# A change to a kernel

A Trainium2 kernel in raw Bass. Each change is traced through the code before it is run; then its result is given, and at the end why.

## The inputs

From the reference program:

~~~python
D_MODEL = 1024
BATCH = 1
SEQ = 512
DEPTH = 4
N_MIXERS = 3
D_FF = 4 * D_MODEL
Q_BLOCK = 128
ROPE_BASE = 10000.0
EPS = 1e-6
NEG_INF = -1e30
MLA_HEADS = 8
MLA_Q_RANK = 256
MLA_KV_RANK = 128
MLA_NOPE = 128
MLA_ROPE = 64
MLA_V = 128
SB_HEADS = 16
SB_HEAD_DIM = D_MODEL // SB_HEADS
RET_HEADS = 4
RET_KEY_DIM = D_MODEL // RET_HEADS
RET_VAL_DIM = 2 * D_MODEL // RET_HEADS
RET_CHUNK = 128
N_MLA_LAYERS = (DEPTH + 2) // 3
N_SB_LAYERS = (DEPTH + 1) // 3
N_RET_LAYERS = DEPTH // 3
DEPTH_2 = 1
HEAD_DIM = 64
ROPE_DIMS = HEAD_DIM // 4
ROPE_THETA = 500000.0
NORM_EPS = 1e-6
NEG_INF_2 = -1e30
NSA_HEADS = 8
NSA_KV_GROUPS = 2
NSA_Q_PER_KV = NSA_HEADS // NSA_KV_GROUPS
CMP_BLOCK = 32
CMP_STRIDE = 16
CMP_HIDDEN = 256
SLC_BLOCK = 64
SLC_TOPN = 16
FORCE_SCORE = 1e3
WIN = 512
NSA_QBLOCK = 64
DIL_PATTERNS = ((128, 1), (512, 4), (2048, 16))
DIL_GROUPS = len(DIL_PATTERNS)
DIL_HEADS_PER_GROUP = 4
DIL_WIDTH = DIL_HEADS_PER_GROUP * HEAD_DIM
DIL_BLOCK = 128
def setup_inputs(seed=0):
    out = dict(first_inputs(seed))
    for name, value in second_inputs(seed + 1).items():
        if name != "x":
            out[name + "_2"] = value
    return out
def setup_inputs(seed=0):
    import zlib
    import numpy as np
    out = dict(_drawn_inputs(seed))
    spreads = {}
    factors = {'mla_q_norm': 4.087,
     'ret_gn_g': 2.841,
     'norm1_g_2': 5.163,
     'nsa_q_norm_2': 8.0,
     'nsa_k_norm_2': 8.0,
     'cmp_pe_k_2': 8.0,
     'cmp_pe_v_2': 7.553,
     'dil_q_norm_2': 8.0,
     'dil_k_norm_2': 8.0,
     'norm2_g_2': 13.544}
    for name, (base, spread) in spreads.items():
        noise = np.random.default_rng([zlib.crc32(name.encode()), seed]).standard_normal(out[name].shape)
        drawn = base * np.exp(spread * noise) if base else spread * noise
        out[name] = __import__('jax').numpy.asarray(drawn.astype(out[name].dtype))
    for name, factor in factors.items():
        out[name] = (out[name] * factor).astype(out[name].dtype)
    return out
~~~

## The kernel

This version passes the check below. Parts that the changes do not touch are left out, as marked.

~~~python
from collections import Counter, namedtuple
from contextlib import ExitStack
import numpy as np
import concourse.bass as bass
from concourse import mybir
T = 512
D = 1024
P = 128
C = D // P
TB = T // P
FF = 4 * D
LAYERS = 4
# ... lines 13 to 16 left out
AHEAD = 2
# ... lines 18 to 21 left out
NSA_H, NSA_G, HD = 8, 2, 64
N_CMP = (T - 32) // 16 + 1
DIL_G, DIL_H = 3, 4
DILATIONS = (1, 4, 16)
PEER_H, PEER_K, NKEY = 8, 16, 128
E2_PART = 32
PARTS = NKEY // E2_PART
BLOCK = 16
SPARSE = 128
# ... lines 31 to 47 left out
LAST_SLOTS = 4
EARLY_SUMS = C
ADA_PIECES = 6
OUT_NORM = (4, 5)
IN_NORM = (6, 7)
# ... lines 53 to 55 left out
STATS = 2 * UNITS
ARENA = 52
# ... lines 58 to 101 left out
def build(nc, wstream, u_rows, v_rows, ada, ada_first, vecs, mats, phase, x_in, positions, out, stages):
# ... lines 103 to 106 left out
    with ctx:
# ... lines 108 to 117 left out
        tmp = rows[:, ARENA + C + 1, :]
# ... lines 119 to 123 left out
        ones = lasting[:, T:T + P]
# ... lines 125 to 128 left out
        gain = scalars[:, 7 * C:11 * C]
# ... lines 130 to 132 left out
        mean_root, mean_inv = small[:, 24:24 + TB], small[:, 28:28 + TB]
        epsb = sb("epsb", [P, 1])
        eps_weighted = sb("eps_weighted", [P, 1])
        seam = sb("seam", [P, 5 * TB + C])
        x_sum, next_root, next_inv, grown, twice_inv = [seam[:, i * TB:i * TB + TB] for i in range(5)]
# ... lines 138 to 140 left out
        ps = ctx.enter_context(nc.psum_tensor("ps", [P, 8, T], f32))
        ident, rot_mla, rot_nsa, window = (mat[:, i, :] for i in range(4))
        flat = arena[:, :, :].rearrange("p c t -> p (c t)")
        h16 = h[:, :, :].bitcast(f16).rearrange("p c (a t) -> p c a t", a=2)
# ... lines 145 to 148 left out
        arena16 = arena[:, :, :].bitcast(f16).rearrange("p c (a t) -> p c a t", a=2)
        latent16 = arena16[:, 29:32]
        latent_gains = [small[:, 12 + k:13 + k] for k in range(3)]
        def cols(a):
            return slice(a * T // 2, (a + 1) * T // 2)
        def by_half(row):
            return row.rearrange("p (a i c) -> p a i c", a=2, i=2)
        scratch = h[:, :, :].rearrange("p k (i a c) -> p k a i c", i=2, a=2)
        def of_half(row, a):
            return by_half(row) if a is None else by_half(row)[:, a]
        def part(k, a):
            return scratch[:, k] if a is None else scratch[:, k, a]
        def sums_before(split, m, a):
            steps = [(k, None) for k in range(C - split)] + [(k, b) for b in range(2) for k in range(C - split, C)]
            at = steps.index((m, a if m >= C - split else None))
# ... lines 164 to 170 stand in the diff
        ada_early = flat[:, 0:C * ADA_FIRST].rearrange("p (b n) -> p b n", n=ADA_FIRST)
        ada_late = flat[:, 32 * T:32 * T + 2 * ADA_FIRST].rearrange("p (b n) -> p b n", n=ADA_FIRST)
        def v(name, i=0, n=1):
# ... lines 174 to 189 left out
        s_whigh = sem("weights_high")
        s_wlow = sem("weights_low")
        s_hhigh = sem("input_high")
        s_hlow = sem("input_low")
# ... lines 194 to 197 left out
        s_mean = sem("token_means")
        s_mroot = sem("token_roots")
        s_minv = sem("token_inverses")
# ... lines 201 to 206 left out
        s_xfirst = sem("x_updated_first_half")
        s_xsum = sem("input_squares_known")
# ... lines 209 to 217 left out
        s_norms = sem("token_norms_spread")
# ... lines 219 to 224 left out
        s_scaled = sem("scaled")
# ... lines 226 to 414 left out
        twice_ = scalars[:, P // 2:P // 2 + P].bitcast(f16).rearrange("p (b c t o) -> p b c t o", b=2, c=4, o=2)
# ... lines 416 to 431 left out
        def _(sp):
# ... lines 433 to 461 left out
            def late(c):
# ... lines 463 to 466 left out
            for n, (kind, layer) in enumerate(stages):
                end = at + slots_of((kind, layer))
# ... lines 469 to 505 left out
            for m in range(C):
                sp.wait_ge(s_x, C * (x_updates(stages) - 1) + m + 1)
# ... lines 508 to 510 left out
        def _(pool):
            def weights_low(j, loops=0):
                pool.wait_ge(s_whigh, loops + (j + 1))
                nc.gpsimd.tensor_tensor(halves[:, j % RING, 1, :], ring[:, j % RING, :], halves[:, j % RING, 0, :],
                                        ALU.subtract).then_inc(s_wlow, 1)
# ... lines 516 to 518 left out
            nc.gpsimd.memset(ones[:, :], 1.0).then_inc(s_ones, 1)
            nc.gpsimd.memset(epsb[:, :], EPS).then_inc(s_ones, 1)
            nc.gpsimd.memset(eps_weighted[:, :], EPS * W_SCALE ** 2).then_inc(s_ones, 1)
            nc.gpsimd.memset(ones16, 1.0).then_inc(s_ones, 1)
            def lows(lo, hi):
                whole = max(hi - lo, 0) // RING
                if whole:
                    with pool.Fori(0, whole) as i:
                        for j in range(RING):
                            weights_low(lo + j, i * RING)
                for n in range(lo + whole * RING, hi):
                    weights_low(n)
            done, end = 0, 0
            for n, stage in enumerate(stages):
# ... lines 533 to 541 left out
                done = max(done, end + AHEAD)
                if stage[0] == "sb":
                    lows(done, end + 24 + AHEAD)
                    done = end + 24 + AHEAD
                    for unit in range(SB_H // 2 * PAIR):
                        pool.wait_ge(s_logh, unit + 1)
                        pair = stick_log16[:, PAIR * (unit // PAIR % 2) + unit % PAIR]
                        nc.gpsimd.tensor_tensor(pair[:, 1], stick_soft[unit % 4], pair[:, 0], ALU.subtract)\
                            .then_inc(s_logl, 1)
                end += slots_of(stage)
                if stage[0] in ("nsa", "peer"):
                    continue
                if n + 1 in GROWN:
                    def add_half(a, chunks):
                        for k in chunks:
# ... lines 557 to 567 stand in the diff
                    continue
                lows(done, end + AHEAD)
                done = end + AHEAD
# ... lines 571 to 573 left out
            first = n_slots - slots_of(stages[-1]) + 8 + E2_PART + U1_FIRST
            lows(done, first + SPLIT_AHEAD)
# ... lines 576 to 604 left out
        def _(pe):
            seen = Counter()
            def bank():
# ... lines 608 to 628 left out
            def token_means(squares, place, first, last, done=s_mean):
# ... lines 630 to 632 left out
                if last:
                    mm.then_inc(done, 1)
            def token_norms(place, inverse=mean_inv):
                seen["minv"] += 1
                pe.wait_ge(s_minv, seen["minv"])
                for tb in range(TB):
                    mm = nc.tensor.matmul(ps[:, place, tb * P:tb * P + P], inverse[:, tb:tb + 1].to_broadcast([P, P]),
                                          ident, start=True, stop=True)
                mm.then_inc(s_norms, 1)
            def input_means(squares, place):
                for k in range(0, C, 2):
                    if k < 4:
                        wait(s_first_pairs, "first_pairs", 1)
                    else:
                        wait(s_last_pairs, "last_pairs", 1)
                    token_means(squares[:, k, :], place, k == 0, k == C - 2)
# ... lines 649 to 672 stand in the diff
                input_means(squares, places[0])
                token_norms(places[1])
            def output_norm(m):
                if m == C - 1:
                    wait(s_osum, "osum", C - 2)
                    token_means(rinv, OUT_NORM[0], True, False)
                    wait(s_osq, "osq", C)
                    token_means(h[:, m, :], OUT_NORM[0], False, True)
                    token_norms(OUT_NORM[1])
# ... lines 682 to 693 left out
            def split_half(out_, buf, k, act16, a, first, last):
# ... lines 695 to 697 left out
                return nc.tensor.matmul(out_[:, cols(a)], low, act16[:, 0, cols(a)], start=False, stop=last)
            def first_halves():
                banks, places = [], []
                for a in range(2):
                    for s in range(C + LAGS[-1]):
                        if s < C:
                            wait(s_hlow, "hlow", 1)
                        for i in range(FIRST):
# ... lines 706 to 708 left out
                            if a + k == 0:
                                banks.append(bank())
                                places.append(slot())
# ... lines 712 to 723 stand in the diff
                places = []
                for i in range(split):
                    b = bank()
# ... lines 727 to 731 left out
                for i in range(split):
                    b = bank()
                    for k, act16 in enumerate(inputs):
                        at = (i * len(inputs) + k) // 8
                        mm = split_half(b, places[at], k % 8, act16, 1, k == 0, k == len(inputs) - 1)
                        if k % 8 == 7:
                            mm.then_inc(s_used, 1)
# ... lines 739 to 746 stand in the diff
                    return
                banks, places = [bank() for _ in range(begun_tiles())], [slot() for _ in range(begun_tiles())]
                for k in range(C):
                    wait(s_hlow, "hlow", 1)
                    for b, w in zip(banks, places):
                        mm = split_tile(b, w, slice(k * P, k * P + P), h16[:, k], k == 0, k == C - 1)
# ... lines 753 to 786 left out
            def row_blocks(rows, places, late):
                pe.wait_ge(s_evac, seen["tile"] - late)
# ... lines 789 to 791 left out
                for i in range(len(rows) + lag + 2):
# ... lines 793 to 802 left out
                    if lag <= i < len(rows) + lag:
# ... lines 804 to 808 left out
                        for sg in r.segs:
# ... lines 810 to 812 left out
                            src = probs(places, i - lag)
# ... lines 814 to 1039 left out
            def pair_rows(pairs, places, fill):
# ... lines 1041 to 1043 left out
                for i in range(n + lag + 1):
# ... lines 1045 to 1055 left out
                    if lag <= i < n + lag:
                        pair = pairs[i - lag]
                        at = 0
                        for s in range(len(pair[0].segs)):
                            for c, row in enumerate(pair):
# ... lines 1061 to 1065 left out
                                src = probs(places, 2 * (i - lag) + c)
# ... lines 1067 to 1094 left out
            def nsa():
# ... lines 1096 to 1152 left out
                inputs = [h16[:, k] for k in range(C)]
                for kind in range(2):
                    for m in range(2):
                        linear(inputs, 1)
                        some_turns(1)
# ... lines 1158 to 1167 stand in the diff
                        some_turns(1)
                        linear(inputs, 1)
                linear(inputs, 1)
                w = ring[:, slot(), :]
                b = bank()
                pe.wait_ge(s_evac, compressed)
                for g in range(NSA_G):
                    for m in range(2):
                        mm = nc.tensor.matmul(b[64 * g:64 * g + 64, 0:N_CMP], w[:, 64 * m:64 * m + 64],
                                              cmp_h[:, 2 * m + g, 0:N_CMP], start=(m == 0), stop=(m == 1))
                mm.then_inc(s_tile, 1)
                b = bank()
                for g in range(NSA_G):
# ... lines 1181 to 1369 left out
        def _(act):
# ... lines 1371 to 1374 left out
            def weights_scale(n, loops=0, slots=0):
                at = seen["used"] + n
                act.wait_ge(s_slot[at % RING], loops * (16 * slots // RING) + 16 * (at // RING + 1))
                nc.scalar.activation(ring[:, at % RING, :], ring[:, at % RING, :], ACT.Copy,
                                     scale=W_SCALE).then_inc(s_wscaled, 1)
            def weights_high(n, loops=0, slots=0):
                weights_scale(n, loops, slots)
                weights_half(n, loops, slots)
            def weights_half(n, loops=0, slots=0):
                at = seen["used"] + n
                act.wait_ge(s_wscaled, loops * slots + (at + 1))
                nc.scalar.activation(halves[:, at % RING, 0, :], ring[:, at % RING, :], ACT.Copy).then_inc(s_whigh, 1)
# ... lines 1387 to 1398 stand in the diff
                feed(seen["used"] + AHEAD)
                act.wait_ge(s_used, seen["used"])
# ... lines 1401 to 1412 left out
            def weighted(dst, slots=0, scale=1.0, func=ACT.Copy):
                b = tile(slots)
                nc.scalar.activation(dst, b, func, scale=scale / W_SCALE).then_inc(s_evac, 1)
            def copy(dst, slots=0, scale=1.0, func=ACT.Copy, n=T):
                b = tile(slots)
                nc.scalar.activation(dst, b[:, 0:n], func, scale=scale).then_inc(s_evac, 1)
            def square(dst, src):
                nc.scalar.activation(dst, src, ACT.Square).then_inc(s_sq, 1)
                seen["sq"] += 1
            def rms(dst, features, n=T):
# ... lines 1423 to 1432 stand in the diff
                    act.wait_ge(s_x, updates - C + k + 1)
                nc.scalar.activation(squares[:, k, :], x[:, k, :], ACT.Square).then_inc(s_xsq, 1)
            def split_input(shift, squares=h, place=IN_NORM[0], first=0, begun=False):
                if seen["x"] // C in GROWN:
                    return
                if not begun:
                    for k in range(first, C):
                        x_square(k, squares, seen["x"])
                    mean_roots(place)
                for k in range(C):
                    act.wait_ge(s_scaled, seen["scaled"] + k + 1)
                    if shift is not None:
                        nc.scalar.activation(h16[:, k, 0], y[:, k, :], ACT.Identity,
                                             bias=mod[:, shift + k:shift + k + 1]).then_inc(s_hhigh, 1)
                    else:
                        nc.scalar.activation(h16[:, k, 0], y[:, k, :], ACT.Copy).then_inc(s_hhigh, 1)
                seen["scaled"] += C
            def out_part(split, k, a, b):
                src = of_half(b, a)
                toks = slice(0, T) if a is None else cols(a)
# ... lines 1453 to 1462 left out
                if a != 1:
                    nc.scalar.activation(y[:, k, toks], b[:, toks], ACT.Copy, scale=1.0 / W_SCALE).then_inc(s_evac, 1)
            def seam(kind):
                split = TAIL[kind]
                stage = seen["x"] // C
                shift = {"ffn": 3 * C, "nsa": None}.get(stages[stage + 1][0], 0)
                last, each = seen["used"], LAST_SLOTS // split
                new = last + LAST_SLOTS
                feed(new)
# ... lines 1472 to 1479 left out
                def scale_next(i):
                    weights_scale(new + i - seen["used"])
                def halve_next(i):
# ... lines 1483 to 1505 stand in the diff
                next_roots(0)
                halve_next(1)
                second(1)
                scale_next(2)
                highs(0, range(0, 1))
                halve_next(2)
                second(2)
                highs(0, range(1, 3))
# ... lines 1514 to 1525 stand in the diff
                seen["early"] = 1
            def out_tile(k, b):
# ... lines 1528 to 1530 left out
                nc.scalar.activation(y[:, k, :], b, ACT.Copy, scale=1.0 / W_SCALE).then_inc(s_evac, 1)
            def output(slots=1, late=False, kind=None):
# ... lines 1533 to 1538 left out
                for k in range(C):
                    out_tile(k, tile(slots))
                    if late and k == 6:
                        b = tile()
                        nc.scalar.activation(mod[:, 2 * C:6 * C], b[:, 2 * C:6 * C], ACT.Copy).then_inc(s_evac, 1)
# ... lines 1544 to 1549 left out
            def row_blocks(rows, places):
# ... lines 1551 to 1553 left out
                for i in range(len(rows) + lag + 3):
                    if i < len(rows):
# ... lines 1556 to 1559 left out
                        nc.scalar.activation(buf, buf, ACT.Exp, scale=q_neg[:, r.qb:r.qb + 1],
                                             bias=row_bias[:, i % 4:i % 4 + 1],
                                             accum_out=small[:, 4 + i % 4:5 + i % 4]).then_inc(s_prob, 1)
                    if lag <= i < len(rows) + lag:
# ... lines 1564 to 1566 left out
                        for s, sg in enumerate(r.segs):
# ... lines 1568 to 1571 left out
                            nc.scalar.activation(turned(places, i - lag)[s][0:nk, 0:n], ps[0:nk, 3 + g % 3, 0:n],
                                                 ACT.Copy).then_inc(s_ptc, 1)
                            seen["pt"] += 1
                    if i >= lag + 3 and rows[i - lag - 3].dest is not None:
                        r = rows[i - lag - 3]
                        act.wait_ge(s_pv, base_pv + i - lag - 2)
                        nc.scalar.activation(r.dest[:, 0], ps[r.out_lo:r.out_lo + r.out_n, 6 + gi % 2, :],
                                             ACT.Copy).then_inc(s_oh, 1)
# ... lines 1580 to 1583 left out
            def mla():
# ... lines 1585 to 1597 left out
                for root, place, features in ((kv_root, KV_NORM[0], 128), (q_root, Q_MEANS, 256)):
                    seen["latmean"] += 1
                    act.wait_ge(s_latmean, seen["latmean"])
                    nc.scalar.activation(root, ps[:, place, 0:TB], ACT.Sqrt, scale=1.0 / features,
                                         bias=eps_weighted[:, 0:1]).then_inc(s_latroot, 1)
# ... lines 1603 to 1628 left out
            def ffn(with_ada):
# ... lines 1630 to 1978 left out
        def _(dve):
            seen = Counter()
            def link(ins):
                seen["vd"] += 1
                ins.then_inc(s_vd, 1)
                dve.wait_ge(s_vd, seen["vd"])
# ... lines 1985 to 1987 left out
            def mul(out_, a, b):
                return nc.vector.tensor_tensor(out_, a, b, ALU.mult)
            def add(out_, a, b):
                return nc.vector.tensor_tensor(out_, a, b, ALU.add)
            def scaled(out_, a, factor, b):
                return nc.vector.scalar_tensor_tensor(out=out_, in0=a, scalar=factor, in1=b, op0=ALU.mult,
                                                      op1=ALU.mult)
# ... lines 1995 to 2013 left out
            def ada_step(g, k, base):
# ... lines 2015 to 2018 left out
                else:
                    dve.wait_ge(s_adas, g * C + (base + k))
                    nc.vector.scalar_tensor_tensor(out=dst, in0=ada_w[:, k % 2, :], scalar=cond[:, k:k + 1],
                                                   in1=dst, op0=ALU.mult, op1=ALU.add).then_inc(s_adas, 1)
            def ada_third(third, chunks=range(C)):
                for k in chunks:
                    n = seen["ada"]
                    if third == 0:
                        src = ada_early[:, k, :]
                        dve.wait_ge(s_adae[k], 16)
                    else:
                        src = ada_late[:, k % 2, :]
                        dve.wait_ge(s_adaw[k % 2], 16 * ((n - EARLY_SUMS) // 2 + 1))
                    dst = ada_sum[:, third * ADA_FIRST:(third + 1) * ADA_FIRST]
                    if k == 0:
                        nc.vector.tensor_scalar(dst, src, cond[:, 0:1], None, ALU.mult).then_inc(s_adas, 1)
                    else:
                        dve.wait_ge(s_adas, n)
                        nc.vector.scalar_tensor_tensor(out=dst, in0=src, scalar=cond[:, k:k + 1], in1=dst,
                                                       op0=ALU.mult, op1=ALU.add).then_inc(s_adas, 1)
                    seen["ada"] += 1
            def inverse(buf, n=T):
                link(nc.vector.reciprocal(buf[:, 0:n], buf[:, 0:n]))
            def halve(pair, src, done, last_done):
                nc.vector.tensor_copy(pair[:, 0], src).then_inc(done, 1)
                seen["vd"] += 1
                dve.wait_ge(done, seen["vd"])
                nc.vector.tensor_tensor(pair[:, 1], src, pair[:, 0], ALU.subtract).then_inc(last_done, 1)
            def head_low(r, gi):
                dve.wait_ge(s_oh, seen["group"] + 1)
                nc.vector.tensor_tensor(r.dest[:, 1], ps[r.out_lo:r.out_lo + r.out_n, 6 + gi % 2, :], r.dest[:, 0],
                                        ALU.subtract).then_inc(s_o, 1)
                seen["group"] += 1
            def inverse_roots():
                seen["norms"] += 1
                dve.wait_ge(s_mroot, seen["norms"])
                nc.vector.reciprocal(mean_inv, mean_root).then_inc(s_minv, 1)
            def norms(place, begun=False):
                if not begun:
                    inverse_roots()
                dve.wait_ge(s_norms, seen["norms"])
# ... lines 2060 to 2065 left out
            def seam(which_out, kind):
                split = TAIL[kind]
                each = LAST_SLOTS // split
                which, shift = {"ffn": (2, 3 * C), "nsa": ("norm1", None)}.get(stages[seen["stage"] + 1][0], (0, 0))
                def second(slot):
                    if (slot + 1) % each == 0:
                        out_sums(split, C - split + slot // each, 1, which_out)
                def chunk(a, k):
# ... lines 2074 to 2103 stand in the diff
                for m in range(C - split, C):
                    out_sums(split, m, 0, which_out)
                grow(0)
                next_inverse(0)
                second(0)
                for k in range(C + 3):
                    chunk(0, k)
                    if k == 2:
                        second(1)
                    if k == 4:
# ... lines 2114 to 2122 stand in the diff
                seen["osum"] += sums_of(split)
                seen["tile"] += C + split
                for k in range(C + 3):
                    chunk(1, k)
                seen["hhigh"] += C
                seen["out"] += C
                dve.wait_ge(s_hlow, seen["hhigh"])
# ... lines 2130 to 2134 left out
            def split_input(which, shift=None, place=IN_NORM[1], squares=h, begun=False):
# ... lines 2136 to 2141 left out
                inverse_ = norms(place, begun)
                if seen["out"] == C:
                    link(nc.vector.tensor_copy(x_sum, ps[:, IN_NORM[0], 0:TB]))
                for k in range(C + 1):
                    if k < C:
                        g = gain[:, which * C + k:which * C + k + 1] if isinstance(which, int) else v(which, k)
                        scaled(y[:, k, :], x[:, k, :], g, inverse_).then_inc(s_scaled, 1)
                        seen["scaled"] += 1
                    if k:
                        j = k - 1
                        dve.wait_ge(s_scaled, seen["scaled"] - int(k < C))
                        dve.wait_ge(s_hhigh, seen["hhigh"] + k)
                        if shift is None:
                            nc.vector.tensor_tensor(h16[:, j, 1], y[:, j, :], h16[:, j, 0], ALU.subtract)\
                                .then_inc(s_hlow, 1)
                        else:
                            nc.vector.scalar_tensor_tensor(out=h16[:, j, 1], in0=y[:, j, :],
                                                           scalar=mod[:, shift + j:shift + j + 1], in1=h16[:, j, 0],
                                                           op0=ALU.add, op1=ALU.subtract).then_inc(s_hlow, 1)
                seen["hhigh"] += C
                dve.wait_ge(s_hlow, seen["hhigh"])
# ... lines 2163 to 2165 left out
            def out_sums(split, m, a, which):
                toks = slice(0, T) if a is None else cols(a)
# ... lines 2168 to 2186 left out
                g = gain[:, which * C + m:which * C + m + 1]
                product = h[:, 4, :] if m == 0 else tmp
                link(nc.vector.scalar_tensor_tensor(out=product[:, toks], in0=y[:, m, toks], scalar=g,
                                                    in1=x[:, m, toks], op0=ALU.mult, op1=ALU.mult))
                if m:
                    so_far = by_half(h[:, 4, :]) if m == 1 else part(7, a)
                    added = add(part(7, a), so_far, of_half(tmp, a))
                    if m == C - 1:
                        added.then_inc(s_bsum, 1)
# ... lines 2196 to 2220 stand in the diff
                        out_sums(TAIL[kind], m, None, which)
                    seam(which, kind)
                    return
                for m in range(1, C - 1):
                    output_sum(m)
                if late:
# ... lines 2227 to 2240 left out
            def finish(which):
                inverse_ = norms(OUT_NORM[1])
# ... lines 2243 to 2250 left out
            def angles(inv, parts=(0, 1)):
# ... lines 2252 to 2255 left out
                for i in parts:
# ... lines 2257 to 2261 left out
                    src = y[:, 0, :]
                    for part in TWO_PI:
                        link(nc.vector.scalar_tensor_tensor(out=r, in0=k, scalar=-part, in1=src, op0=ALU.mult,
                                                            op1=ALU.add))
                        src = r
# ... lines 2267 to 2273 left out
            def row_blocks(rows, places, between):
# ... lines 2275 to 2278 left out
                for i in range(len(rows) + lag + 4):
# ... lines 2280 to 2303 left out
                    if 1 <= i < len(rows) + 1:
# ... lines 2305 to 2307 left out
                        total = small[:, 4 + (i - 1) % 4:5 + (i - 1) % 4]
# ... lines 2309 to 2490 left out
            def pair_rows(pairs, places):
# ... lines 2492 to 2494 left out
                for i in range(n + lag + 3):
# ... lines 2496 to 2518 left out
                    if i >= lag + 3 and pairs[i - lag - 3][0].dest is not None:
                        row = pairs[i - lag - 3][0]
                        dve.wait_ge(s_oh, seen["group"] + 1)
                        nc.vector.tensor_tensor(row.dest[:, 1], ps[:, 5 + row.group % 2, :], row.dest[:, 0],
                                                ALU.subtract).then_inc(s_o, 1)
                        seen["group"] += 1
                    if 1 <= i < n + 1:
                        for c, row in enumerate(pairs[i - 1]):
                            rw = 2 * (i - 1) + c
                            buf = probs(places, rw)[:, 0:sum(sg.keys for sg in row.segs)]
                            total = small[:, 8 + rw % 8:9 + rw % 8]
# ... lines 2530 to 2534 left out
                            nc.vector.tensor_scalar(buf, buf, inv, 1.0 if row.gate is None else row.gate,
                                                    ALU.mult, ALU.mult).then_inc(s_normed, 1)
                seen["row"] += 2 * n
            def nsa():
                base = seen["used"]
                every = v("nsa_q", 0, 10)
                nc.vector.tensor_scalar(every, every, 1.0 / W_SCALE, None, ALU.mult).then_inc(s_gains, 1)
                dve.wait_ge(s_gains, 1)
                for name in ("nsa_q", "dil_q"):
                    gain_ = v(name, 0, VEC_WIDTHS[name])
                    nc.vector.tensor_scalar(gain_, gain_, HD ** -0.5, None, ALU.mult).then_inc(s_gains, 1)
                split_input("norm1")
                heads = ident[0:STATS, 0:STATS].rearrange("p (a o) -> p a o", o=1).to_broadcast([STATS, STATS, HD])
# ... lines 2548 to 2550 left out
                tiles(8)
                for kind, name in enumerate(("pe_k", "pe_v")):
# ... lines 2553 to 2559 stand in the diff
                cos, sin = const("nsa", "cos"), const("nsa", "sin")
                def inverse_norms(n):
                    seen["statr"] += 1
                    dve.wait_ge(s_statr, seen["statr"])
                    nc.vector.reciprocal(y[0:STATS, 5, 0:n], y[0:STATS, 4, 0:n]).then_inc(s_rr, 1)
                def roped(u, chunk, cos_, sin_, n):
                    seen["spread"] += 1
                    dve.wait_ge(s_spread, seen["spread"])
                    link(mul(y[:, 6, 0:n], ps[:, 4 + u % 2, 0:n], sin_))
                    link(mul(chunk, chunk, cos_))
                    link(add(chunk, chunk, y[:, 6, 0:n]))
                    mul(chunk, chunk, ps[:, 6 + u % 2, 0:n]).then_inc(s_rope, 1)
# ... lines 2572 to 2584 left out
                for m in range(8):
                    dve.wait_ge(s_sig, 2 * m + 2)
                    for depth, dst, weight in ((4, y[:, m, :], arena[:, 28 + m, :]),
# ... lines 2588 to 2592 left out
                        nc.vector.scalar_tensor_tensor(out=dst, in0=ps[:, seen["tile"] % LIN_BANKS, :],
                                                       scalar=1.0 / W_SCALE, in1=weight, op0=ALU.mult,
                                                       op1=ALU.mult).then_inc(s_evac, 1)
# ... lines 2596 to 2598 left out
                for m in range(C):
                    dve.wait_ge(s_used, base + 60 + m + 1)
                    nc.vector.scalar_tensor_tensor(out=x[:, m, :], in0=ps[:, 4 + m % 4, :], scalar=1.0 / W_SCALE,
                                                   in1=x[:, m, :], op0=ALU.mult, op1=ALU.add).then_inc(s_x, 1)
# ... lines 2603 to 2613 left out
            def experts():
# ... lines 2615 to 2687 left out
                sums, inverse_ = gate_sums, gate_scales
                link(nc.vector.tensor_reduce(out=sums, in_=e, axis=AX.X, op=ALU.add))
                link(nc.vector.reciprocal(inverse_, sums))
                total = inverse_.rearrange("p (h o) -> p h o", o=1).to_broadcast([P, TB * PEER_H, PEER_K])
# ... lines 2692 to 2717 left out
                def one_hots(batch, part):
# ... lines 2719 to 2733 left out
                    for a in range(2):
                        last = nc.vector.tensor_tensor(
# ... lines 2736 to 2881 left out
    kind, layer = stage
# ... lines 2883 to 2998 left out
    for kind in PHASE_WIDTHS:
# ... lines 3000 to 3016 left out
~~~

## The check

Each version is built for the chip and then run in the instruction-level simulator with its race detector on. The run must end, and the outputs must be finite and agree with the reference within bounds. A version can fail by a data race, a semaphore race, a deadlock, NaN or inf, wrong values, a read of memory that it has not written, or a refusal by the build. The simulator fills memory that was never written with NaN and refuses most reads of bytes that still belong to an earlier tile.

## Change 1, to the kernel above

~~~diff
--- before.py
+++ after.py
@@ -164,7 +164,13 @@
             return len([k for k, _ in steps[:at + 1] if 0 < k < C - 1])
         def sums_of(split):
             return C - split - 1 + 2 * (split - 1)
-        MEAN_COLS = (0, TB, 2 * TB)
+        HALF_BANKS = (5, 7)
+        CHUNK_BANKS = (4, 6)
+        half_sums, half_growth, half_products, half_root, half_next_root, half_term, half_total = [
+            [ps[:, bank, 2 * i:2 * i + 2] for bank in HALF_BANKS] for i in range(7)]
+        half_out, half_in = [[ps[:, bank, i * T // 2:(i + 1) * T // 2] for bank in HALF_BANKS] for i in range(2)]
+        def chunk_place(k):
+            return ps[:, CHUNK_BANKS[k % 2], 0:T // 2]
         ada_high = flat[:, 32 * T:32 * T + 3 * D].bitcast(f16)
         ada_low = pc[:, 0:3 * D].bitcast(f16)
         ones16 = same[:, 0:P]
@@ -557,11 +563,10 @@
                             pool.wait_ge(s_normed_out, C * (2 * n - 1) + C * a + k + 1)
                             nc.gpsimd.tensor_tensor(x[:, k, cols(a)], x[:, k, cols(a)], y[:, k, cols(a)], ALU.add)\
                                 .then_inc(s_x if a else s_xfirst, 1)
-                    lows(done, end + 2)
-                    add_half(0, range(0, 4))
-                    weights_low(end + 2)
-                    add_half(0, range(4, 6))
-                    weights_low(end + 3)
+                    lows(done, end + 1)
+                    for i in range(3):
+                        add_half(0, range(2 * i, 2 * i + 2))
+                        weights_low(end + 1 + i)
                     add_half(0, range(6, C))
                     add_half(1, range(C))
                     done = end + FIRST
@@ -649,24 +654,25 @@
             def half_means(a):
                 wait(s_ysum, "ysum", 1)
                 sums = [rinv[:, t * P:t * P + P] for t in (2 * a, 2 * a + 1)]
-                half_mean(a, 0, sums)
+                half_mean(half_sums[a], sums)
                 wait(s_csum, "csum", 1)
-                half_mean(a, 1, [scratch[:, 6, a, i, :] for i in range(2)])
+                half_mean(half_growth[a], [scratch[:, 6, a, i, :] for i in range(2)])
                 wait(s_bsum, "bsum", 1)
-                half_mean(a, 2, [scratch[:, 7, a, i, :] for i in range(2)]).then_inc(s_mean, 1)
-            def half_mean(a, kind, sums):
-                at = MEAN_COLS[kind] + 2 * a
+                half_mean(half_products[a], [scratch[:, 7, a, i, :] for i in range(2)]).then_inc(s_mean, 1)
+            def half_mean(place, sums):
                 for i in range(2):
-                    mm = nc.tensor.matmul(ps[:, OUT_NORM[0], at + i:at + i + 1], sums[i], ones[:, 0:1],
+                    mm = nc.tensor.matmul(place[:, i:i + 1], sums[i], ones[:, 0:1],
                                           start=(i == 0), stop=True, skip_group_check=True)
                 return mm
-            def half_norms(a, place, inverse):
-                seen["minv"] += 1
+            def half_norms(a):
+                seen["minv"] += 2
                 pe.wait_ge(s_minv, seen["minv"])
-                for tb in (2 * a, 2 * a + 1):
-                    mm = nc.tensor.matmul(ps[:, place, tb * P:tb * P + P], inverse[:, tb:tb + 1].to_broadcast([P, P]),
-                                          ident, start=True, stop=True)
-                mm.then_inc(s_norms, 1)
+                for place, inverse in ((half_out[a], mean_inv), (half_in[a], next_inv)):
+                    for i in range(2):
+                        mm = nc.tensor.matmul(place[:, i * P:i * P + P],
+                                              inverse[:, 2 * a + i:2 * a + i + 1].to_broadcast([P, P]),
+                                              ident, start=True, stop=True)
+                    mm.then_inc(s_norms, 1)
             def input_norm(squares, places=IN_NORM):
                 if seen["x"] // C in GROWN:
                     return
@@ -712,12 +718,10 @@
                             mm = split_half(banks[i], places[i], k, h16[:, k], a, k == 0, k == C - 1)
                             if a and k == C - 1:
                                 mm.then_inc(s_used, 1)
-                        if a == 0 and s == 3:
+                        if a == 0 and s == 2:
                             half_means(1)
-                        if a == 0 and s == 6:
-                            half_norms(1, OUT_NORM[1], mean_inv)
-                        if a == 0 and s == 7:
-                            half_norms(1, IN_NORM[1], next_inv)
+                        if a == 0 and s == 5:
+                            half_norms(1)
             def output_linear(inputs, kind, after=lambda m: None):
                 split = TAIL[kind]
                 linear(inputs, C - split, after=after)
@@ -739,8 +743,7 @@
                             if at == 0:
                                 half_means(0)
                             if at == 1:
-                                half_norms(0, OUT_NORM[1], mean_inv)
-                                half_norms(0, IN_NORM[1], next_inv)
+                                half_norms(0)
             def first_tiles():
                 if seen["x"] // C in GROWN:
                     first_halves()
@@ -1158,10 +1161,10 @@
                         b = bank()
                         for late in range(2):
                             w = slot()
-                            src = arena16[:, 44 + 2 * kind + late].rearrange("p a (g c s) -> p a g c s", g=NSA_G, s=8)
+                            src = arena16[:, 44 + 2 * kind + late].rearrange("p a (s g c) -> p a s g c", g=NSA_G, s=8)
                             for t in range(8):
                                 mm = split_tile(b[:, 0:2 * N_CMP].rearrange("p (g c) -> p g c", g=NSA_G), w,
-                                                slice(t * P, t * P + P), src[:, :, :, late:late + N_CMP, t],
+                                                slice(t * P, t * P + P), src[:, :, t, :, late:late + N_CMP],
                                                 late + t == 0, late == 1 and t == 7)
                             mm.then_inc(s_used, 1)
                         compressed = seen["tile"]
@@ -1387,12 +1390,15 @@
             def feed(upto):
                 while seen["fed"] < min(upto, n_slots):
                     feed_one(seen["fed"])
+            seen["prescaled"] = -1
             def wait_freed(n):
                 if n >= RING:
                     act.wait_ge(s_used, n - RING + 1)
             def feed_one(n):
                 wait_freed(n)
-                weights_high(n - seen["used"])
+                if n > seen["prescaled"]:
+                    weights_scale(n - seen["used"])
+                weights_half(n - seen["used"])
                 seen["fed"] += 1
             def use(slots):
                 seen["used"] += slots
@@ -1423,10 +1429,10 @@
                 b = tile()
                 nc.scalar.activation(dst[:, 0:n], b[:, 0:n], ACT.Sqrt, scale=1.0 / features,
                                      bias=epsb[:, 0:1]).then_inc(s_evac, 1)
-            def mean_roots(place, toks=slice(0, TB)):
+            def mean_roots(place):
                 seen["mean"] += 1
                 act.wait_ge(s_mean, seen["mean"])
-                nc.scalar.activation(mean_root[:, toks], ps[:, place, toks], ACT.Sqrt, scale=1.0 / D,
+                nc.scalar.activation(mean_root, ps[:, place, 0:TB], ACT.Sqrt, scale=1.0 / D,
                                      bias=epsb[:, 0:1]).then_inc(s_mroot, 1)
             def x_square(k, squares, updates):
                 if updates:
@@ -1483,23 +1489,27 @@
                     act.wait_ge(s_used, new + i - RING + 1)
                     weights_half(new + i - seen["used"])
                     seen["fed"] += 1
+                def out_roots(a):
+                    seen["mean"] += 1
+                    act.wait_ge(s_mean, seen["mean"])
+                    nc.scalar.activation(half_root[a], half_sums[a], ACT.Sqrt, scale=1.0 / D,
+                                         bias=epsb[:, 0:1]).then_inc(s_mroot, 1)
                 def next_roots(a):
-                    toks = slice(2 * a, 2 * a + 2)
                     seen["xsum"] += 1
                     act.wait_ge(s_xsum, seen["xsum"])
-                    nc.scalar.activation(next_root[:, toks], x_sum[:, toks], ACT.Sqrt, scale=1.0 / D,
+                    nc.scalar.activation(half_next_root[a], x_sum[:, 2 * a:2 * a + 2], ACT.Sqrt, scale=1.0 / D,
                                          bias=epsb[:, 0:1]).then_inc(s_mroot, 1)
                 def highs(a, chunks):
                     for k in chunks:
                         act.wait_ge(s_scaled, seen["scaled"] + C * a + k + 1)
                         if shift is not None:
-                            nc.scalar.activation(h16[:, k, 0, cols(a)], y[:, k, cols(a)], ACT.Identity,
+                            nc.scalar.activation(h16[:, k, 0, cols(a)], chunk_place(k), ACT.Identity,
                                                  bias=mod[:, shift + k:shift + k + 1]).then_inc(s_hhigh, 1)
                         else:
-                            nc.scalar.activation(h16[:, k, 0, cols(a)], y[:, k, cols(a)], ACT.Copy)\
+                            nc.scalar.activation(h16[:, k, 0, cols(a)], chunk_place(k), ACT.Copy)\
                                 .then_inc(s_hhigh, 1)
                 scale_next(0)
-                mean_roots(OUT_NORM[0], slice(0, 2))
+                out_roots(0)
                 halve_next(0)
                 second(0)
                 scale_next(1)
@@ -1514,12 +1524,15 @@
                 scale_next(3)
                 second(3)
                 halve_next(3)
-                highs(0, range(3, 6))
-                mean_roots(OUT_NORM[0], slice(2, 4))
-                highs(0, range(6, 7))
+                highs(0, range(3, 5))
+                out_roots(1)
+                highs(0, range(5, 6))
                 next_roots(1)
-                highs(0, range(7, C))
+                highs(0, range(6, C))
                 highs(1, range(C))
+                if stages[stage + 1][0] != "ffn":
+                    scale_next(4)
+                    seen["prescaled"] = new + 4
                 seen["scaled"] += 2 * C
                 seen["osum"] += sums_of(split)
                 seen["used"] += LAST_SLOTS
@@ -2074,30 +2087,30 @@
                     toks = cols(a)
                     if k < C:
                         if k == 0:
-                            dve.wait_ge(s_norms, seen["norms"] - 1)
+                            dve.wait_ge(s_norms, seen["norms"])
                         at = which_out * C + k
-                        scaled(y[:, k, toks], y[:, k, toks], gain[:, at:at + 1], ps[:, OUT_NORM[1], toks])\
+                        scaled(y[:, k, toks], y[:, k, toks], gain[:, at:at + 1], half_out[a])\
                             .then_inc(s_normed_out, 1)
                     if 2 <= k < C + 2:
                         j = k - 2
-                        if j == 0:
-                            dve.wait_ge(s_norms, seen["norms"])
                         if a:
                             dve.wait_ge(s_x, seen["out"] + j + 1)
                         else:
                             dve.wait_ge(s_xfirst, seen["out"] - C + j + 1)
+                        if a or j >= 2:
+                            dve.wait_ge(s_hlow, seen["hhigh"] + j - 1)
                         g = gain[:, which * C + j:which * C + j + 1] if isinstance(which, int) else v(which, j)
-                        scaled(y[:, j, toks], x[:, j, toks], g, ps[:, IN_NORM[1], toks]).then_inc(s_scaled, 1)
+                        scaled(chunk_place(j), x[:, j, toks], g, half_in[a]).then_inc(s_scaled, 1)
                         seen["scaled"] += 1
                     if k >= 3:
                         j = k - 3
                         dve.wait_ge(s_scaled, seen["scaled"] - int(k < C + 2))
                         dve.wait_ge(s_hhigh, seen["hhigh"] + j + 1)
                         if shift is None:
-                            nc.vector.tensor_tensor(h16[:, j, 1, toks], y[:, j, toks], h16[:, j, 0, toks], ALU.subtract)\
+                            nc.vector.tensor_tensor(h16[:, j, 1, toks], chunk_place(j), h16[:, j, 0, toks], ALU.subtract)\
                                 .then_inc(s_hlow, 1)
                         else:
-                            nc.vector.scalar_tensor_tensor(out=h16[:, j, 1, toks], in0=y[:, j, toks],
+                            nc.vector.scalar_tensor_tensor(out=h16[:, j, 1, toks], in0=chunk_place(j),
                                                            scalar=mod[:, shift + j:shift + j + 1],
                                                            in1=h16[:, j, 0, toks],
                                                            op0=ALU.add, op1=ALU.subtract).then_inc(s_hlow, 1)
@@ -2114,9 +2127,9 @@
                         second(2)
                     if k == 5:
                         second(3)
-                    if k == C:
+                    if k == 7:
                         grow(1)
-                    if k == C + 1:
+                    if k == 8:
                         next_inverse(1)
                 seen["hhigh"] += C
                 seen["gsq"] += C
@@ -2196,25 +2209,24 @@
                     else:
                         link(added)
             def grow(a):
-                toks = slice(2 * a, 2 * a + 2)
-                growth, product = [ps[:, OUT_NORM[0], at + 2 * a:at + 2 * a + 2] for at in MEAN_COLS[1:]]
-                mean_inv_, twice_, grown_, sum_ = mean_inv[:, toks], twice_inv[:, toks], grown[:, toks], x_sum[:, toks]
+                inverse_, sum_ = mean_inv[:, 2 * a:2 * a + 2], x_sum[:, 2 * a:2 * a + 2]
+                term, total = half_term[a], half_total[a]
                 seen["norms"] += 1
                 dve.wait_ge(s_mroot, seen["norms"])
-                nc.vector.reciprocal(mean_inv_, mean_root[:, toks]).then_inc(s_minv, 1)
+                nc.vector.reciprocal(inverse_, half_root[a]).then_inc(s_minv, 1)
                 dve.wait_ge(s_minv, seen["norms"])
-                link(nc.vector.tensor_scalar(twice_, mean_inv_, 2.0, None, ALU.mult))
-                link(mul(grown_, growth, mean_inv_))
-                link(mul(grown_, grown_, mean_inv_))
-                link(add(sum_, sum_, grown_))
-                link(mul(grown_, product, twice_))
-                link(add(sum_, sum_, grown_))
-                nc.vector.tensor_scalar(sum_, sum_, 0.0, None, ALU.max).then_inc(s_xsum, 1)
+                link(mul(term, half_growth[a], inverse_))
+                link(mul(term, term, inverse_))
+                link(add(total, sum_, term))
+                crossed = grown[:, 2 * a:2 * a + 2]
+                link(mul(crossed, half_products[a], inverse_))
+                link(nc.vector.scalar_tensor_tensor(out=total, in0=crossed, scalar=2.0, in1=total, op0=ALU.mult,
+                                                    op1=ALU.add))
+                nc.vector.tensor_scalar(sum_, total, 0.0, None, ALU.max).then_inc(s_xsum, 1)
             def next_inverse(a):
-                toks = slice(2 * a, 2 * a + 2)
                 seen["norms"] += 1
                 dve.wait_ge(s_mroot, seen["norms"])
-                nc.vector.reciprocal(next_inv[:, toks], next_root[:, toks]).then_inc(s_minv, 1)
+                nc.vector.reciprocal(next_inv[:, 2 * a:2 * a + 2], half_next_root[a]).then_inc(s_minv, 1)
             def output(which, late=False, kind=None):
                 if seen["stage"]:
                     for m in range(C - TAIL[kind]):
@@ -2553,7 +2565,7 @@
                     raw = arena[:, 6 + kind, :].rearrange("p (c s) -> p c s", s=8)
                     for late in range(2):
                         pos = v(name, 8 * late, 8).rearrange("p (o s) -> p o s", o=1).to_broadcast([P, T // 8, 8])
-                        link(add(tmp.rearrange("p (c s) -> p c s", s=8), raw, pos))
+                        link(add(tmp.rearrange("p (s c) -> p c s", s=8), raw, pos))
                         halve(arena16[:, 44 + 2 * kind + late], tmp, s_vd, s_pe)
                         seen["pe"] += 1
                         dve.wait_ge(s_pe, seen["pe"])
~~~

### Trace

1. The diff, hunk by hunk.
   - Constants: MEAN_COLS goes. Per-half places appear in PSUM banks 5 and 7 (2-column places at columns 0 to 13, then half_out 0:256 and half_in 256:512), plus chunk places in banks 4 and 6.
   - Pool: `weights_low(end + 1)` moves after two adds.
   - PE: half_mean and half_norms use the new places; `s_minv` steps by 2; the calls in first_halves move to s=2 and s=5.
   - NSA: the compressed input is stored s-major, on PE and DVE.
   - ACT: `prescaled`, out_roots, roots in PSUM, highs from chunk_place, scale_next(4).
   - DVE: chunk, grow, next_inverse; `grow(1)` at k=7, next_inverse(1) at k=8.

2. Do the half places overlap live data? In half 0, bank 5 holds sums 0:2, growth 2:4, products 4:6, root 6:8, next_root 8:10, term 10:12 and total 12:14. half_norms overwrites columns 0:512. It first waits for `seen["minv"] += 2`, so both reciprocals are complete. The second reads half_next_root, which follows s_xsum, whose instruction reads total. Everything in the bank is dead by then.

3. Do the has_written bits spoil half_mean? With i=0, start=True clears the bank's bits and writes column 0. With i=1, start=False finds column 1 clear and overwrites. Growth starts again at columns 2 and 3; the clear removes bits, not data, as the Trainium skill's PSUM page says. The sums survive.

4. Are the new PSUM operands legal? The same page allows a VectorE instruction one PSUM tensor input. `mul(term, half_growth[a], inverse_)` has one; `mul(term, term, inverse_)` has one. `add(total, sum_, term)` takes sum_ from SBUF. The scalar_tensor_tensor has `crossed` in SBUF and total in PSUM. `scaled(chunk_place(j), x, g, half_in[a])` has one, and each low has one against h16. All PSUM writes are fp32, and no Pool instruction or DMA touches these places.

5. Is grow's arithmetic the same? growth·inv² + sum, then + 2·product·inv, then the clamp into sum_. The old form used 2·inv as twice_. Same value. Each step is linked, including term in place; the last reads total after its link.

6. Is a chunk place overwritten early, or read by two engines at once? Half 0, DVE step k=2 writes chunk 0 (bank 4) and k=3 writes chunk 1 (bank 6). Then low 0 waits for high 0 and reads bank 4, while ACT can only be in bank 6. At k=4, j=2 writes bank 4 after `s_hlow >= base + 1`, which is low 0. At k=9, j=7 waits for base+6, lows 0 to 5; bank 6 was last used by chunk 5. Each low followed its high, so ACT has left that bank too.

7. Half boundary: seen["hhigh"] has grown by 8. j=0 waits for old base + 7, so low 6 (bank 4) is complete. j=1 waits for old base + 8, low 7 (bank 6). j=2 waits for one low of half 1, issued at k=3. No wait asks for a low not yet issued.

8. Do other engines meet in banks 5 and 7? During half 0, DVE reads bank 5 for chunks. ACT's out_roots(1) and next_roots(1) and PE's half_means(1) use bank 7. DVE enters bank 7 in grow(1) after s_mroot. ACT re-enters after s_xsum, when DVE is only in chunk(0, 8), banks 4 and 5. PE's half_norms(1) follows both inverses. Ordered.

9. Does the moved schedule deadlock? PE at s=2 needs three lows, then waits for ysum, csum and bsum of half 1, produced by second(3), issued after chunk(0, 5). DVE needs no PE result from first_halves before that. ACT reaches out_roots(1) after high 4, which needs chunk(0, 6). DVE's chunk(0, 7) needs high 4, then grow(1) waits for that root. chunk(0, 8) needs high 5, issued before next_roots(1); next_inverse(1) follows. PE at s=5 has six lows, the last from chunk(0, 8), and then waits for that inverse. The chain closes.

10. s_norms: grow(0) and next_inverse(0) bring the count to N+2. half_norms(0) gives two increments, and chunk(0, 0) waits for N+2. Half 1 gives N+4. Equal.

11. Pool: index end comes from lows, then adds 0-1, end+1, adds 2-3, end+2, adds 4-5, end+3. weights_low(end+1) needs halve_next(1), which ACT issues before high 0. end+2 needs halve_next(2), after high 0, whose add was already made. end+3 needs halve_next(3), after highs 1 and 2. None needs an add still behind it. The printed lines leave `done` below end+1 for an sb stage; lines 533 to 541 are left out.

12. Prescaling: scale_next(4) handles slot new+4 after fed has become new+4. Later feed_one(new+4) finds n equal to prescaled, skips the scale and does the half, whose wait `s_wscaled >= at + 1` counts the earlier one. Larger n scale normally, so s_wscaled stays in slot order. Its s_slot wait comes after ACT's last high, so PE can finish first_halves and free slots. Could another path scale that slot twice? The ffn stage is excluded; the other stages' direct calls are left out, and the printed tile path uses feed.

13. Is h overwritten before half_means(1) reads it? scratch half 1 covers float columns 128:256 and 384:512. highs(0) and the lows of half 0 cover 0:128 and 256:384. highs(1) follows out_roots(1), which waited for s_mean. Safe, with the means now earlier.

14. y no longer receives the scaled value; the printed readers, ACT highs and DVE lows, all use chunk_place. Pool's reads of y precede s_x, for which DVE waits. PE's next writes to banks 4 and 6 follow all 16 low waits. Of the earlier uses of bank 6, input means and outputs of attention were consumed before the output sums.

15. NSA: DVE writes tmp[s·64 + c] from raw[c·8 + s], c in 0..63. PE reads (s g c) with g=2, c=32, so index t·64 + g·32 + c. Previously it read (g·32 + c)·8 + t. Same token; the slice 1:32 fits 32, and shapes [P, 2, 2, 31] agree. The intervening halve copies the row flat.

16. Weighing: no fault followed. The riskiest access is the chunk_place rewrite at the half boundary, closed by `dve.wait_ge(s_hlow, seen["hhigh"] + j - 1)` with hhigh already raised by 8. What remains is a left-out caller that might rescale slot new+4, or an unseen use of banks 4 or 6. The forecast is a pass.

Verdict before the run: it passes the check (chance of passing: 85 in 100).

### Result

The version passed the check. It also gave the right result on a Trainium2 chip.

## Why change 1 passed

A near version failed with a data race:

~~~text
RaceCondition: Single-core race (core 0)
WRITE(ps) without proper synchronization with prior op READ(ps) which is DVE instruction #450, but this WRITE is only synchronized with DVE instructions through #447.
Prior Instruction I-34227 : DVE TensorScalarPtr wait:S[input_high]>=17 out=[dt.float16@h_set+512:[[8192, 128], [1, 256]]] in=[dt.float32@ps_set+2048:[[4096, 128], [1, 256]], dt.float32@scalars_set+8:[[192, 128], [1, 1]], dt.float16@h_set:[[8192, 128], [1, 256]]] op0=AluOpType.add reverse0=False op1=AluOpType.subtract reverse1=False apply_transpose=False is_tensor_scalar_addr=False is_scalar_tensor_tensor=True is_tensor_tensor_scan=False negate_second_output=False  update:S[input_low]++1
[cut]
~~~

From that version to this one:

~~~diff
--- before.py
+++ after.py
@@ -2098,4 +2098,6 @@
                         else:
                             dve.wait_ge(s_xfirst, seen["out"] - C + j + 1)
+                        if a or j >= 2:
+                            dve.wait_ge(s_hlow, seen["hhigh"] + j - 1)
                         g = gain[:, which * C + j:which * C + j + 1] if isinstance(which, int) else v(which, j)
                         scaled(chunk_place(j), x[:, j, toks], g, half_in[a]).then_inc(s_scaled, 1)
~~~

The easiest place to break is the reuse of `chunk_place(k)`. Two banks, `CHUNK_BANKS = (4, 6)`, now carry values that used to have a separate row of `y` for each chunk. Chunk j+2 therefore overwrites what low j reads, on the same DVE queue.

The guard is `if a or j >= 2: dve.wait_ge(s_hlow, seen["hhigh"] + j - 1)`. With base 16, j=2 waits for 17, which is the increment of low 0. In half 1 `seen["hhigh"]` has risen by 8, so j=0 and j=1 wait for lows 6 and 7 of half 0.

The near version lacks only these two lines. Its message names the read, DVE #450: it waits `S[input_high]>=17`, reads `ps_set+2048` (2048 / 512 = bank 4) and increments `input_low`, so it is low 0 of half 0. The write is synchronized only through #447. It is likely the scaled write of chunk 2, the next one into bank 4.

ACT is kept off the bank because each low waits for its high and each reuse waits for that low. The Trainium skill's Vector page measures stale reads after writes on that engine, not this write after a read, so what the near version would do on a chip is not shown here.

The trace in hindsight. The forecast was right. Steps 6 and 7 decided it: they name the reuse of banks 4 and 6, the waits within a half and those across the boundary, and their counts recount correctly.

Step 8 is false in "DVE is only in chunk(0, 8), banks 4 and 5". That call also makes low 5, which reads `chunk_place(5)` in bank 6, so the banks are 4, 5 and 6. Bank 7 stays free of it, and the step's conclusion stands.

Step 11 (`done` for an sb stage), step 12 (direct scaling calls elsewhere) and step 14 (earlier uses of bank 6) rested partly on left-out lines. The pass settles these doubts for the built program.

To carry over. When per-chunk rows are replaced by two alternating PSUM banks, check that each rewrite waits for the last reader of that bank's previous chunk, even on the same engine, and recount that wait where one half's loop follows the other.
